# A change to a kernel

A Trainium2 kernel in raw Bass. Each change is traced through the code before it is run; then its result is given, and at the end why.

## The inputs

From the reference program:

~~~python
D_MODEL = 1024
BATCH = 1
SEQ = 1024
DEPTH = 2
DEC_BATCH = 8
DEC_SEQ = 4
PAST_LEN = 512
PAGE_SIZE = 128
N_EVEN = (DEPTH + 1) // 2
N_ODD = DEPTH // 2
RET_H = 4
RET_DK = 128
RET_DV = 128
RET_CHUNK = 128
ROPE_BASE = 10000.0
ATT_H = 4
ATT_DH = 128
ATT_BLOCK = 128
IDX_H = 8
IDX_DIM = 64
TOPK_MAX = 256
REL_BUCKETS = 32
REL_MAX_DIST = 128
POOL_WINDOWS = (2, 4, 8, 16)
POOL_GROUPS = 4
POOL_DIM = D_MODEL // 2
POOL_GC = POOL_DIM // POOL_GROUPS
POOL_PAST = 15
D_INNER = D_MODEL // 2
SSM_P = 64
SSM_H = D_INNER // SSM_P
SSM_G = 2
SSM_N = 128
CONV_W = 4
CONV_DIM = D_INNER + 2 * SSM_G * SSM_N
SSD_CHUNK = 128
FF_DIM = -(-8 * D_MODEL // (3 * 256)) * 256
EPS = 1e-6
EVEN_SPLITS = (RET_H * RET_DK, RET_H * RET_DK, RET_H * RET_DV, RET_H * RET_DV,
               ATT_H * ATT_DH, ATT_H * ATT_DH, ATT_H * ATT_DH, IDX_H * IDX_DIM, IDX_DIM, IDX_H)
EVEN_PROJ = sum(EVEN_SPLITS)
ODD_SPLITS = (POOL_DIM, D_INNER, CONV_DIM, SSM_H)
ODD_PROJ = sum(ODD_SPLITS)
~~~

The reference program's inputs, by name, type and shape:

~~~text
x_prompt: float32 [1, 1024, 1024]
x_sample: float32 [8, 4, 1024]
cache_k: float32 [1, 40, 128, 4, 128]
cache_v: float32 [1, 40, 128, 4, 128]
cache_kidx: float32 [1, 40, 128, 64]
state_ret: float32 [1, 8, 4, 128, 128]
state_pool: float32 [1, 8, 15, 512]
state_conv: float32 [1, 8, 3, 1024]
state_ssm: float32 [1, 8, 8, 64, 128]
page_table: int32 [8, 4]
norm_mix: float32 [2, 1024]
norm_ffn: float32 [2, 1024]
w_in_even: float32 [1, 1024, 4168]
w_out_even: float32 [1, 1024, 1024]
q_norm: float32 [1, 128]
k_norm: float32 [1, 128]
rel_bias: float32 [32, 4]
w_in_odd: float32 [1, 1024, 2056]
w_out_odd: float32 [1, 1024, 1024]
pool_w: float32 [1, 4, 128, 128]
pool_scale: float32 [1, 512]
conv_w: float32 [1, 4, 1024]
conv_b: float32 [1, 1024]
dt_bias: float32 [1, 8]
a_log: float32 [1, 8]
d_skip: float32 [1, 8]
ssm_norm: float32 [1, 512]
w_gate: float32 [2, 1024, 2816]
w_up: float32 [2, 1024, 2816]
w_down: float32 [2, 2816, 1024]
~~~

## The kernel

This version passes the check below. Parts that the changes do not touch are left out, as marked.

~~~python
import math
from contextlib import ExitStack
import numpy as np
import concourse.bass as bass
from concourse import mybir
F32 = mybir.dt.float32
F32R = mybir.dt.float32r
I32 = mybir.dt.int32
U32 = mybir.dt.uint32
ALU = mybir.AluOpType
ACT = mybir.ActivationFunctionType
AX = mybir.AxisListType
P = 128
D = 1024
KD = D // P
SEQ = 1024
NB, NT = 8, 4
NS = NB * NT
T = SEQ + NS
# ... lines 20 to 32 left out
PW = 512
# ... lines 34 to 36 left out
CW = 4
CD = 1024
# ... lines 39 to 119 left out
def build_program(nc, ins, outs, const_dram, place, kept):
    with ExitStack() as whole:
        g = Room()
        g.nc = nc
        g.ins, g.outs = ins, outs
# ... lines 125 to 128 left out
        g.sem = new_semaphore
        g.slot_sems = lambda name, n: [new_semaphore(f"{name}{i}") for i in range(n)]
        g.ps = whole.enter_context(nc.psum_tensor("ps", [P, 8, 512], F32))
# ... lines 132 to 135 left out
        def scratch(name, shape):
            return nc.dram_tensor(name, shape, F32).ap()
# ... lines 138 to 141 left out
        def room(stack, name, shape, dt=F32, side=None):
            return stack.enter_context(nc.sbuf_tensor(name, shape, dt, side=side))
        g.room = room
# ... lines 145 to 190 left out
def stage_load(g):
# ... lines 192 to 194 left out
    with ExitStack() as st:
        ring = g.room(st, "x_rows", [P, 3, D])
        block = st.enter_context(nc.Block())
        @block.sync
        def _(sp):
            sp.dma_start(g.cst[:, :], g.const_dram[:, 0:g.kept]).then_inc(consts_in, 16)
            for t in range(TILES):
                if t >= 3:
                    sp.wait_ge(rows_turned, 2 * (t - 2))
                src = g.ins["x_prompt"][0, t * P:(t + 1) * P, :] if t < SMP else \
                    g.ins["x_sample"].rearrange("b t d -> (b t) d")
                sp.dma_start(ring[0:rows(t), t % 3, :], src).then_inc(rows_in[t % 3], 16)
        @block.gpsimd
        def _(pool):
            for n, (w, l) in enumerate((("norm_mix", 0), ("norm_mix", 1), ("norm_ffn", 0), ("norm_ffn", 1))):
                with nc.allow_non_contiguous_dma("a vector of 1024 across the partitions"):
                    pool.dma_start(g.gain[:, n, :], g.ins[w][l].rearrange("(k p) -> p k", p=P)).then_inc(gains_in, 16)
            pool.wait_ge(gains_in, 64)
# ... lines 213 to 227 left out
        def _(dve):
            for n in range(2 * TILES):
                t, half = n // 2, n % 2
                dve.wait_ge(rows_turned, n + 1)
                dve.tensor_copy(g.xt[:, 4 * half:4 * half + 4, t * P:t * P + rows(t)],
                                g.ps[:, n % 4, :].rearrange("p (k i) -> p k i", k=4)[:, :, 0:rows(t)]
                                ).then_inc(rows_placed, 1)
# ... lines 235 to 239 left out
        n_scalar, n_tensor, n_vector, _ = split_norm(g, which, tag, sq, total[:, :])
        block = st.enter_context(g.nc.Block())
        @block.sync
        def _(sp):
            if spill:
                for k in range(KD):
                    sp.dma_start(g.xt_spill[:, k, :], g.xt[:, k, :]).then_inc(spilled, 16)
                sp.wait_ge(spilled, 16 * KD)
        @block.scalar
        def _(act):
            n_scalar(act)
        @block.tensor
        def _(pe):
            n_tensor(pe)
        @block.vector
        def _(dve):
            n_vector(dve)
def stage_index(g):
    nc = g.nc
    w_in, w_rounded, w_split = g.slot_sems("ix_weights", 2), g.sem("ix_rounded"), g.sem("ix_split")
# ... lines 260 to 262 left out
    projected, copied = g.sem("ix_projected"), g.sem("ix_copied")
    stored = g.sem("ix_stored")
    scored, rectified, weighted = g.sem("ix_scored"), g.sem("ix_rectified"), g.sem("ix_weighted")
    pages_turned, pages_placed = g.sem("ix_turned"), g.sem("ix_placed")
    chain = g.sem("ix_chain")
# ... lines 268 to 272 left out
    with ExitStack() as st:
# ... lines 274 to 293 left out
        block = st.enter_context(nc.Block())
# ... lines 295 to 318 left out
        def _(pool):
            pool.memset(qz[:, :, :, :, :], 0.0).then_inc(placed_rows, 1)
            pool.wait_ge(table_in, 16)
            pool.tensor_scalar(ids[:, :], table[:, :], float(PAGE), g.c("page_row"), ALU.mult, ALU.add
                               ).then_inc(placed_rows, 1)
            pool.wait_ge(placed_rows, 2)
            for n in range(NB * NPAGE):
                for c in range(2):
                    pool.indirect_dma_start(out=pages[:, n, c, :], out_offset=None, in_=key_rows,
                                            in_offset=bass.IndirectOffsetOnAxis(ap=ids[:, n:n + 1], axis=0)
                                            ).then_inc(w_pages, 16)
# ... lines 330 to 428 left out
        def _(dve):
            done = [0]
            def link(op):
                done[0] += 1
                op.then_inc(chain, 1)
                dve.wait_ge(chain, done[0])
# ... lines 435 to 503 left out
def stage_project_even(g):
    nc = g.nc
    projected, copied = g.sem("pe_projected"), g.sem("pe_copied")
    w_in, w_rounded, w_split = g.sem("pe_weights"), g.sem("pe_rounded"), g.sem("pe_split")
    stored = g.slot_sems("pe_stored", 4)
    found, replaced = g.sem("pe_found"), g.sem("pe_replaced")
    with ExitStack() as st:
# ... lines 511 to 515 left out
        block = st.enter_context(nc.Block())
# ... lines 517 to 566 left out
        def _(pool):
            for n in range(EVEN_TM * KD):
                m, k = n // KD, n % KD
                pool.wait_ge(w_rounded, n + 1)
                pool.tensor_tensor(wl[:, m % 2, k, :], w[:, k, :], wh[:, m % 2, k, :].bitcast(F32), ALU.subtract
                                   ).then_inc(w_split, 1)
        @block.vector
        def _(dve):
            done = [0, 0]
# ... lines 576 to 591 left out
def stage_retention(g):
# ... lines 593 to 598 left out
    turned, copied, scored, masked, made, state = (g.sem(f"rt_{n}") for n in
                                                   ("turned", "copied", "scored", "masked", "made", "state"))
    s_turned, s_copied, s_laid, s_scored, s_masked, s_made, s_out, s_kv, s_kv_read = (
        g.sem(f"rt_s_{n}") for n in ("turned", "copied", "laid", "scored", "masked", "made", "out", "kv", "kv_read"))
    gated, mixed, placed, state_out, chain = (g.sem(f"rt_{n}") for n in
                                              ("gated", "mixed", "placed", "state_out", "chain"))
    rms_ready, root_ready = g.sem("rt_rms"), g.sem("rt_root")
    with ExitStack() as st:
# ... lines 607 to 624 left out
        block = st.enter_context(nc.Block())
        ident = g.c("ident")
# ... lines 627 to 629 left out
        def src(m):
            return g.proj[m, 0:SEQ, :].rearrange("(c p) n -> p c n", p=P)
        def rotate(engine, which, link):
            buf, decay, done = ((q, "ret_q", q_rotated), (k, "ret_k", k_rotated))[which]
# ... lines 634 to 636 left out
            def group(n):
# ... lines 638 to 641 left out
                first, second = part[:, :, :, 0, :], part[:, :, :, 1, :]
# ... lines 643 to 675 left out
        def _(pool):
            done = [0]
            def link(op):
                done[0] += 1
                op.then_inc(k_chain, 1)
                pool.wait_ge(k_chain, done[0])
# ... lines 682 to 799 left out
        def _(dve):
            done = [0]
            def link(op):
                done[0] += 1
                op.then_inc(chain, 1)
                dve.wait_ge(chain, done[0])
# ... lines 806 to 853 left out
def stage_attention_prep(g):
    nc = g.nc
    zeroed, q_in, k_in, v_in, small_in = (g.sem(f"ap_{n}") for n in ("zeroed", "q_in", "k_in", "v_in", "small_in"))
    rms, root, chain = g.sem("ap_rms"), g.sem("ap_root"), g.sem("ap_chain")
    normed_q, normed_k, stored = g.sem("ap_normed_q"), g.sem("ap_normed_k"), g.sem("ap_stored")
    turned, placed = g.sem("ap_turned"), g.sem("ap_placed")
    bias_made, bias_read, bias_out, hank_in = (g.sem(f"ap_bias_{n}") for n in ("made", "read", "out", "in"))
    with ExitStack() as st:
# ... lines 862 to 868 left out
        block = st.enter_context(nc.Block())
# ... lines 870 to 896 left out
        def _(pool):
            for buf in (q, k, g.va):
                pool.memset(buf[:, SMP, :], 0.0).then_inc(zeroed, 1)
# ... lines 900 to 915 left out
        def _(act):
            act.wait_ge(bias_made, 1)
            act.copy(row[:, :], g.ps[0:H, 7, 0:384]).then_inc(bias_read, 1)
            for n in range(2):
                act.wait_ge(rms, n + 1)
                act.activation(ms[:, n, :], ms[:, n, :], ACT.Sqrt).then_inc(root, 1)
            for n, (which, t) in enumerate(jobs):
                act.wait_ge(turned, n + 1)
                act.copy((g.qt, g.kt)[which][:, :, t * P:t * P + rows(t)],
                         g.ps[:, n % 4, :].rearrange("p (h i) -> p h i", h=H)[:, :, 0:rows(t)]).then_inc(placed, 1)
        @block.vector
        def _(dve):
            done = [0]
            def link(op):
                done[0] += 1
                op.then_inc(chain, 1)
                dve.wait_ge(chain, done[0])
# ... lines 933 to 936 left out
            for n, (buf, arrived, normed) in enumerate(((k, k_in, normed_k), (q, q_in, normed_q))):
# ... lines 938 to 941 left out
                dve.tensor_scalar(ms[:, n, :], ms[:, n, :], 1.0 / P, EPS, ALU.mult, ALU.add).then_inc(rms, 1)
# ... lines 943 to 956 left out
def stage_attention_prompt(g):
    nc = g.nc
    logits, summed, negated, powered, total, scaled = (g.sem(f"at_{n}") for n in
                                                       ("logits", "masked", "negated", "powered", "total", "scaled"))
    turned, copied, made, placed = (g.sem(f"at_{n}") for n in ("turned", "copied", "made", "placed"))
    units = [(t, h) for t in range(SMP) for h in range(H)]
    with ExitStack() as st:
# ... lines 964 to 968 left out
        block = st.enter_context(nc.Block())
# ... lines 970 to 974 left out
        def _(sp):
            with nc.allow_non_contiguous_dma("a small table"):
                sp.dma_start(table[:, :], g.ins["page_table"].rearrange("b n -> (b n)").partition_broadcast(P)
                             ).then_inc(table_in, 16)
        @block.gpsimd
        def _(pool):
            pool.wait_ge(table_in, 16)
            pool.tensor_scalar(g.ids[:, :], table[:, :], float(PAGE), g.c("page_row"), ALU.mult, ALU.add
                               ).then_inc(ids_ready, 1)
            pool.wait_ge(ids_ready, 1)
            for b in range(HELD):
                gather_pages(g, pool, "cache_k", b, g.k_in[b])
# ... lines 987 to 989 left out
        def _(pe):
            def logit(n):
                t, h = units[n]
                b0 = 2 * (n % 2)
                if n >= 2:
                    pe.wait_ge(summed, n - 1)
# ... lines 996 to 1004 left out
            def turn(n, m):
                t, h = units[n]
                pe.wait_ge(scaled, n + 1)
                for j0 in range(0, t + 1, 4):
# ... lines 1009 to 1013 left out
                    last.then_inc(turned, 1)
# ... lines 1015 to 1033 left out
        def _(act):
            def drain(n, m):
# ... lines 1036 to 1038 left out
                for j0 in range(0, t + 1, 4):
                    nb = min(4, t + 1 - j0)
                    act.wait_ge(turned, m + 1)
# ... lines 1042 to 1053 left out
        def _(dve):
# ... lines 1055 to 1057 left out
            def mask(n):
# ... lines 1059 to 1063 left out
                if n >= 3:
                    dve.wait_ge(turned, banks(n - 2))
                dve.tensor_tensor_reduce(lg[:, n % 3, 0:keys], two, chosen, 1.0, -3e38, ALU.add, ALU.max,
                                         stat[:, n % 3, 0:1]).then_inc(summed, 1)
                dve.wait_ge(summed, n + 1)
# ... lines 1069 to 1088 left out
def stage_attention_sample(g):
    nc = g.nc
    cleared, rb_in = g.sem("as_cleared"), g.sem("as_rb_in")
    k_in, v_in = g.k_in, g.slot_sems("as_v_in", NB)
    laid, turned, placed, logits = (g.sem(f"as_{n}") for n in ("laid", "turned", "placed", "logits"))
    masked, negated, powered, scaled = (g.sem(f"as_{n}") for n in ("masked", "negated", "powered", "scaled"))
    p_turned, p_placed, made, chain = (g.sem(f"as_{n}") for n in ("p_turned", "p_placed", "made", "chain"))
    ptz_cleared, out_read, out_turned = g.sem("as_ptz_cleared"), g.sem("as_out_read"), g.sem("as_out_turned")
    with ExitStack() as st:
# ... lines 1098 to 1108 left out
        block = st.enter_context(nc.Block())
        @block.sync
        def _(sp):
            with nc.allow_non_contiguous_dma("small tables"):
                for t in range(NT):
                    sp.dma_start(rb[32 * t:32 * t + 32, :], g.ins["rel_bias"]).then_inc(rb_in, 16)
        @block.gpsimd
        def _(pool):
            pool.memset(qz[:, :, :, :, :, :], 0.0).then_inc(cleared, 1)
            for n in range(HELD, 2 * NB):
                before = n - HELD
                if before < NB:
                    pool.wait_ge(turned, H * (before + 1))
                else:
                    pool.wait_ge(made, before - NB + 1)
                if n < NB:
                    gather_pages(g, pool, "cache_k", n, k_in[n])
                else:
                    gather_pages(g, pool, "cache_v", n - NB, v_in[n - NB])
        @block.tensor
        def _(pe):
# ... lines 1130 to 1135 left out
            for b in range(NB):
                pe.wait_ge(k_in[b], 16 * NPAGE)
                for h in range(H):
# ... lines 1139 to 1144 left out
                    last.then_inc(turned, 1)
# ... lines 1146 to 1157 left out
            pe.transpose(g.ps[0:NS, 7, 0:P], lg[:, PAST:KEYS], g.c("ident")).then_inc(p_turned, 1)
# ... lines 1159 to 1171 left out
        def _(act):
            for n in range(NB * H):
                b, h = n // H, n % H
                act.wait_ge(turned, n + 1)
                if b >= 2:
                    act.wait_ge(logits, b - 1)
                act.copy(kts[:, b % 2, h, :], g.ps[:, n % 4, :]).then_inc(placed, 1)
            act.wait_ge(negated, 1)
            act.activation(lg[:, :], lg[:, :], ACT.Exp, bias=stat[:, 1:2], accum_out=stat[:, 2:3]
                           ).then_inc(powered, 1)
        @block.vector
        def _(dve):
            done = [0]
            def link(op):
                done[0] += 1
                op.then_inc(chain, 1)
                dve.wait_ge(chain, done[0])
# ... lines 1189 to 1191 left out
            dve.wait_ge(cleared, 1)
# ... lines 1193 to 1218 left out
def stage_project_out(g, weight, tag, reload):
    nc = g.nc
    x_in, made, added = (g.sem(f"{tag}_{n}") for n in ("stream", "made", "added"))
    w_in, w_rounded, w_split = g.slot_sems(f"{tag}_weights", 2), g.sem(f"{tag}_w_rounded"), g.sem(f"{tag}_w_split")
    rounded, split = g.sem(f"{tag}_rounded"), g.sem(f"{tag}_split")
    with ExitStack() as st:
# ... lines 1225 to 1227 left out
        block = st.enter_context(nc.Block())
        @block.sync
        def _(sp):
            for m in range(KD):
                if m >= 2:
                    sp.wait_ge(w_split, m - 1)
                sp.dma_start(w[:, m % 2, :].rearrange("p (k n) -> p k n", k=KD),
                             weight[:, m * P:(m + 1) * P].rearrange("(k p) n -> p k n", p=P)
                             ).then_inc(w_in[m % 2], 16)
        @block.gpsimd
        def _(pool):
            if reload:
                for k in range(KD):
                    pool.dma_start(g.xt[:, k, :], g.xt_spill[:, k, :]).then_inc(x_in, 16)
        @block.tensor
        def _(pe):
            for m in range(KD):
                pe.wait_ge(w_split, m + 1)
                if m >= 2:
                    pe.wait_ge(added, m - 1)
                for k in range(KD):
                    if m == 0:
                        pe.wait_ge(split, k + 1)
                    cols = slice(k * P, (k + 1) * P)
                    last = split_passes(g, pe, 4 * (m % 2), wh[:, m % 2, cols], wl[:, m % 2, cols], g.hh[:, k, :],
                                        g.hl[:, k, :], k == 0, k == KD - 1)
                last.then_inc(made, 1)
        @block.scalar
        def _(act):
            def high(m):
                act.wait_ge(w_in[m % 2], 16 * (m // 2 + 1))
                if m >= 2:
                    act.wait_ge(made, m - 1)
                act.copy(wh[:, m % 2, :], w[:, m % 2, :]).then_inc(w_rounded, 1)
            act.copy(g.hh[:, 0, :], g.ht[:, 0, :]).then_inc(rounded, 1)
            high(0)
            for k in range(1, KD):
                act.copy(g.hh[:, k, :], g.ht[:, k, :]).then_inc(rounded, 1)
            for m in range(1, KD):
                high(m)
        @block.vector
        def _(dve):
# ... lines 1270 to 1280 left out
            for m in range(KD):
# ... lines 1282 to 1287 left out
                dve.tensor_tensor(xv, g.ps[:, 4 * (m % 2):4 * (m % 2) + 3, 0:THIRD], xv, ALU.add).then_inc(added, 1)
def split_norm(g, which, tag, sq, total):
    squared, added, summed, mean_ready, root_ready, inverted = (
        g.sem(f"{tag}_{n}") for n in ("squared", "added", "summed", "mean", "root", "inverse"))
    scaled, rounded, normed = g.sem(f"{tag}_scaled"), g.sem(f"{tag}_rounded"), g.sem(f"{tag}_normed")
    def scalar(act):
# ... lines 1294 to 1299 left out
        for k in range(KD):
            act.wait_ge(scaled, k + 1)
            act.copy(g.hh[:, k, :], sq[:, k % 2, :]).then_inc(rounded, 1)
    def tensor(pe):
# ... lines 1304 to 1307 left out
        last.then_inc(summed, 1)
    def vector(dve):
        for k in range(KD):
# ... lines 1311 to 1313 left out
            else:
                dve.wait_ge(added, k)
                dve.tensor_tensor(total, total, sq[:, k % 2, :], ALU.add).then_inc(added, 1)
        dve.wait_ge(summed, 1)
        dve.tensor_scalar(total.rearrange("p (c n) -> p c n", c=3), g.ps[:, 0:3, 0:THIRD], 1.0 / D, EPS,
                          ALU.mult, ALU.add).then_inc(mean_ready, 1)
# ... lines 1320 to 1335 left out
def split_passes(g, pe, b0, weight_high, weight_low, high, low, first, final, out_rows=P):
# ... lines 1337 to 1341 left out
def stage_ffn(g, layer):
# ... lines 1343 to 1353 left out
    with ExitStack() as st:
# ... lines 1355 to 1361 left out
        block = st.enter_context(nc.Block())
# ... lines 1363 to 1375 left out
        def _(sp):
            def load(kind, x, first=False):
                if not first:
                    sp.wait_ge(split[kind], x)
                if kind == "D":
                    c, half = x
                    src = source["D"][bass.ds(c * 2 * P, 2 * P), half * 512:(half + 1) * 512]
                    sp.dma_start(raw["D"].rearrange("p (k n) -> p k n", k=2),
                                 src.rearrange("(k p) n -> p k n", p=P)).then_inc(raw_in["D"], 16)
# ... lines 1385 to 1454 left out
        def _(act):
            def high(kind, x, first=False):
# ... lines 1457 to 1459 left out
                act.copy(wh[kind][:, :], raw[kind]).then_inc(rounded[kind], 1)
            def activate(f, first=False):
# ... lines 1462 to 1464 left out
                act.activation(thirds(gate), g.ps[:, 0:3, 0:THIRD], ACT.Silu).then_inc(silu, 1)
            def hid(par, half, f):
                act.wait_ge(joined, f + 1)
                act.copy(hidh[:, par, half, :], prod).then_inc(hid_high, 1)
# ... lines 1469 to 1490 left out
        def _(dve):
# ... lines 1492 to 1507 left out
            def add(c, half):
                for m in range(4):
                    dve.wait_ge(made["D"], 8 * c - 7 + 4 * half + m)
                    xv = thirds(g.xt[:, 4 * half + m, :])
                    dve.tensor_tensor(xv, g.ps[:, 3 * (m % 2):3 * (m % 2) + 3, 0:THIRD], xv, ALU.add
                                      ).then_inc(added, 1)
            def chunk(c, par):
# ... lines 1515 to 1518 left out
                join(2 * c, first=at(c, 0))
                low("U", 2 * c + 1)
                hid(par, 0, 2 * c)
                if not at(c, 0):
                    add(c, 0)
# ... lines 1524 to 1530 left out
                if not at(c, 0):
                    add(c, 1)
# ... lines 1533 to 1536 left out
            for half in range(2):
                low("D", 2 * CHUNKS - 2 + half)
                add(CHUNKS, half)
def stage_store(g):
    nc = g.nc
    turned, copied, stored = g.sem("out_turned"), g.sem("out_copied"), g.slot_sems("out_stored", 4)
    with ExitStack() as st:
        ring = g.room(st, "out_rows", [P, 4, 512])
        block = st.enter_context(nc.Block())
        @block.tensor
        def _(pe):
            for n in range(2 * TILES):
                t, half = n // 2, n % 2
                if n >= 4:
                    pe.wait_ge(copied, n - 3)
                for k in range(4):
                    last = pe.transpose(g.ps[0:rows(t), n % 4, k * P:(k + 1) * P],
                                        g.xt[:, 4 * half + k, t * P:t * P + rows(t)], g.c("ident"))
                last.then_inc(turned, 1)
        @block.vector
        def _(dve):
            for n in range(2 * TILES):
                t = n // 2
                dve.wait_ge(turned, n + 1)
                if n >= 4:
                    dve.wait_ge(stored[n % 4], 16 * (n // 4))
                dve.tensor_copy(ring[0:rows(t), n % 4, :], g.ps[0:rows(t), n % 4, :]).then_inc(copied, 1)
        @block.sync
        def _(sp):
            for n in range(2 * TILES):
                t, half = n // 2, n % 2
                sp.wait_ge(copied, n + 1)
                dst = g.outs["y_prompt"][0, t * P:(t + 1) * P, half * 512:(half + 1) * 512] if t < SMP else \
                    g.outs["y_sample"].rearrange("b t d -> (b t) d")[:, half * 512:(half + 1) * 512]
                sp.dma_start(dst, ring[0:rows(t), n % 4, :]).then_inc(stored[n % 4], 16)
            for slot in range(4):
                sp.wait_ge(stored[slot], 16 * len(range(slot, 2 * TILES, 4)))
XW = CW - 1 + SEQ + NB * (CW - 1 + NT)
UW = PPAST + SEQ
def stage_odd(g, keep):
    with ExitStack() as st:
        g.z = g.room(st, "od_z", [P, TILES, 512], F32, "right")
        g.dt = g.room(st, "od_dt", [P, TILES, SH], F32, "right")
        g.xb = g.room(st, "od_xb", [P, CD // P, XW], F32, "right")
        with ExitStack() as pool_room:
            g.up = g.room(pool_room, "od_up", [P, 4, UW], F32, "right")
            g.us = g.room(pool_room, "od_us", [P, 4, PPAST + NT, NB], F32, "right")
            with ExitStack() as normed:
                g.halves(normed, "odd")
                stage_norm(g, 1, "n2")
# ... lines 1587 to 1593 stand in the diff
def stage_odd_project(g):
    nc = g.nc
    made, copied = g.sem("op_made"), g.sem("op_copied")
    w_in, w_rounded, w_split = (g.sem(f"op_{n}") for n in ("weights", "rounded", "split"))
# ... lines 1598 to 1606 stand in the diff
    def width(m):
        return P if m < NF - 1 else SH
    with ExitStack() as st:
        w = g.room(st, "op_w", [P, KD * P])
        wh = g.room(st, "op_wh", [P, 2, KD * P], F32R)
        wl = g.room(st, "op_wl", [P, 2, KD * P], F32R)
# ... lines 1613 to 1618 stand in the diff
            for m in range(NF):
                if m >= 1:
                    sp.wait_ge(w_split, m)
                with nc.allow_non_contiguous_dma("the last block has eight columns"):
                    sp.dma_start(w[:, 0:KD * width(m)].rearrange("p (k n) -> p k n", k=KD),
                                 weight[:, first_col(m):first_col(m) + width(m)].rearrange("(k p) n -> p k n", p=P)
                                 ).then_inc(w_in, 16)
# ... lines 1626 to 1637 stand in the diff
                pe.wait_ge(copied, m + 1)
                for b in range(3):
                    n = 3 * (m - ZF) + b
                    if n >= 2:
                        pe.wait_ge(placed, n - 1)
                    for t in range(4 * b, min(4 * b + 4, TILES)):
                        at = (t - 4 * b) * P
                        last = pe.transpose(g.ps[0:rows(t), 3 + 4 * (n % 2), at:at + width(m)],
                                            zt[0:width(m), t * P:t * P + rows(t)],
                                            g.c("ident")[0:width(m), 0:width(m)])
                    last.then_inc(turned, 1)
            for m in range(NF):
# ... lines 1650 to 1654 left out
                    last = split_passes(g, pe, 4 * (m % 2), wh[:, m % 2, cols], wl[:, m % 2, cols], g.hh[:, k, :],
                                        g.hl[:, k, :], k == 0, k == KD - 1, width(m))
                last.then_inc(made, 1)
                if m == 4:
                    pe.wait_ge(hist_in, 32)
                    for n in range(12):
                        if n >= 2:
                            pe.wait_ge(hist_placed, n - 1)
                        src, r = (hu[:, n * P:(n + 1) * P], UROWS) if n < 4 else (hx[:, (n - 4) * P:(n - 3) * P], XROWS)
# ... lines 1664 to 1669 stand in the diff
        @block.scalar
        def _(act):
            def high(m):
                act.wait_ge(w_in, 16 * (m + 1))
# ... lines 1674 to 1679 stand in the diff
            for m in range(NF):
                act.wait_ge(made, m + 1)
                b0 = 4 * (m % 2)
                third = SEQ - 2 * THIRD
                if m < ZF:
                    if m < 4:
                        dst, at = g.up[:, m, :], PPAST
                        smp = g.us[:, m, PPAST:PPAST + NT, :]
                    else:
                        dst, at = g.xb[:, m - 4, :], CW - 1
                        smp = g.xb[:, m - 4, CW - 1 + SEQ:XW].rearrange("p (r b) -> p r b", b=NB)[:, CW - 1:, :]
                    act.copy(dst[:, at:at + 2 * THIRD].rearrange("p (c n) -> p c n", c=2), g.ps[:, b0:b0 + 2, 0:THIRD])
                    act.copy(dst[:, at + 2 * THIRD:at + SEQ], g.ps[:, b0 + 2, 0:third])
                    act.copy(smp, g.ps[:, b0 + 2, third:THIRD].rearrange("p (b t) -> p t b", b=NB)
# ... lines 1694 to 1706 stand in the diff
                dve.wait_ge(w_rounded, m + 1)
# ... lines 1708 to 1714 stand in the diff
                        dve.wait_ge(hist_turned, n + 1)
                        if n < 4:
                            dst = g.us[:, n, 0:PPAST, :]
                            src = g.ps[:, 3 + 4 * (n % 2), 0:UROWS].rearrange("p (b r) -> p r b", b=NB)
                        else:
# ... lines 1720 to 1728 stand in the diff
                for b in range(3):
                    n = 3 * (m - ZF) + b
                    dve.wait_ge(turned, n + 1)
                    at, tiles = (m - ZF) * P, slice(4 * b, min(4 * b + 4, SMP))
                    room = g.z[:, :, at:at + P] if m < NF - 1 else g.dt
                    src = g.ps[:, 3 + 4 * (n % 2), :].rearrange("p (t i) -> p t i", t=4)[:, :, 0:width(m)]
                    if b < 2:
                        dve.tensor_copy(room[:, tiles, :], src).then_inc(placed, 1)
                    else:
                        dve.tensor_copy(room[0:NS, SMP, :], src[0:NS, 0, :]).then_inc(placed, 1)
def stage_pool(g):
    nc = g.nc
    w_in, diff, mixed, placed = (g.sem(f"po_{n}") for n in ("weights", "diff", "mixed", "placed"))
    turned, copied, stored, chain = (g.sem(f"po_{n}") for n in ("turned", "copied", "stored", "chain"))
    with ExitStack() as st:
# ... lines 1744 to 1746 left out
        ssum = g.room(st, "po_ssum", [P, 2, PPAST + NT, NB])
        d = g.room(st, "po_d", [P, 2, T])
        tail = g.room(st, "po_tail", [NS, 2, PW])
        block = st.enter_context(nc.Block())
        @block.sync
        def _(sp):
            sp.dma_start(pw[:, :, :], g.ins["pool_w"][0].rearrange("g c d -> c g d")).then_inc(w_in, 16)
            with nc.allow_non_contiguous_dma("a vector of 512 across the partitions"):
                sp.dma_start(scale[:, :], g.ins["pool_scale"][0].rearrange("(g p) -> p g", p=P)).then_inc(w_in, 16)
            sp.dma_start(g.outs["pool_sample"][0][:, 0:PPAST - NT, :], g.ins["state_pool"][0][:, NT:PPAST, :]
                         ).then_inc(stored, 16)
            sp.wait_ge(copied, 2)
            sp.dma_start(g.outs["pool_prompt"][0, 0], tail[0:PPAST, 0, :]).then_inc(stored, 16)
            for t in range(NT):
                sp.dma_start(g.outs["pool_sample"][0][:, PPAST - NT + t, :], tail[t * NB:(t + 1) * NB, 1, :]
                             ).then_inc(stored, 16)
            sp.wait_ge(stored, 16 * (NT + 2))
        @block.tensor
        def _(pe):
            for m in range(4):
                pe.transpose(g.ps[0:PPAST, 6, m * P:(m + 1) * P], g.up[:, m, SEQ:UW], g.c("ident"))
                last = pe.transpose(g.ps[0:NS, 7, m * P:(m + 1) * P], g.us[:, m, PPAST:, :].rearrange("p t b -> p (t b)"),
                                    g.c("ident"))
            last.then_inc(turned, 1)
            pe.wait_ge(w_in, 32)
# ... lines 1772 to 1780 left out
        def _(act):
            act.wait_ge(turned, 1)
            act.copy(tail[0:PPAST, 0, :], g.ps[0:PPAST, 6, :]).then_inc(copied, 1)
            act.copy(tail[0:NS, 1, :], g.ps[0:NS, 7, :]).then_inc(copied, 1)
            act.wait_ge(w_in, 32)
            for m in range(4):
                act.wait_ge(mixed, m + 1)
                act.activation(g.ht[:, m, :].rearrange("p (c n) -> p c n", c=3),
                               g.ps[:, 3 * (m % 2):3 * (m % 2) + 3, 0:THIRD], ACT.Copy, scale=scale[:, m:m + 1]
                               ).then_inc(placed, 1)
        @block.vector
        def _(dve):
            done = [0]
            def link(op):
                done[0] += 1
                op.then_inc(chain, 1)
                dve.wait_ge(chain, done[0])
            for m in range(4):
# ... lines 1799 to 1802 left out
                src, ssrc = g.up[:, m, :], g.us[:, m, :, :]
                for s in range(m + 1):
# ... lines 1805 to 1807 left out
                    dve.tensor_tensor(dst[:, lo:UW], src[:, lo:UW], src[:, lo - sh:UW - sh], ALU.add)
                    link(dve.tensor_tensor(sdst[:, lo:, :], ssrc[:, lo:, :], ssrc[:, lo - sh:PPAST + NT - sh, :],
                                           ALU.add))
                    src, ssrc = dst, sdst
                head = g.c("pool_head")[:, m * PPAST:(m + 1) * PPAST]
                link(dve.tensor_tensor(src[:, PPAST:2 * PPAST], src[:, PPAST:2 * PPAST], head, ALU.mult))
                inv = 1.0 / 2 ** (m + 1)
                dve.tensor_tensor(d[:, m % 2, 0:PPAST], src[:, PPAST:2 * PPAST], g.up[:, m, PPAST:2 * PPAST],
                                  ALU.subtract)
                dve.scalar_tensor_tensor(out=d[:, m % 2, PPAST:SEQ], in0=src[:, 2 * PPAST:UW], scalar=inv,
                                         in1=g.up[:, m, 2 * PPAST:UW], op0=ALU.mult, op1=ALU.subtract)
# ... lines 1819 to 1888 stand in the diff
    turned, copied = g.sem("sd_turned"), g.sem("sd_copied")
    dt_abs, dt_exp, dt_one, dt_log, dt_ready = (g.sem(f"sd_dt_{n}") for n in ("abs", "exp", "one", "log", "ready"))
    cum, cum_ready, powers = g.sem("sd_cum"), g.sem("sd_cum_ready"), g.sem("sd_powers")
    spread_done, decay, weighted, xs, xs_w = (g.sem(f"sd_{n}") for n in ("spread", "decay", "weighted", "xs", "xs_w"))
    made, state, chain = g.sem("sd_made"), g.sem("sd_state"), g.sem("sd_chain")
    st_in, st_turned, st_placed = g.slot_sems("sd_st_in", 2), g.sem("sd_st_turned"), g.sem("sd_st_placed")
    s_laid, s_xw, s_up, s_new = (g.sem(f"sd_s_{n}") for n in ("laid", "xw", "up", "new"))
    tables_ready, cum_high, cum_split, negative = (g.sem(f"sd_{n}") for n in
                                                   ("tables", "cum_high", "cum_split", "negative"))
# ... lines 1898 to 1903 left out
    with ExitStack() as st:
# ... lines 1905 to 1913 left out
        csth = g.room(st, "sd_cst_high", [SH, T], F32R)
        cstl = g.room(st, "sd_cst_low", [SH, T], F32R)
# ... lines 1916 to 1932 left out
        block = st.enter_context(nc.Block())
        ident = g.c("ident")
        def heads(ap):
            return ap.rearrange("p (h e) -> p h e", h=SH)
        state_rows = g.ins["state_ssm"][0].rearrange("b h p n -> b (h p) n")
        out_rows = g.outs["ssm_sample"][0].rearrange("b h p n -> b (h p) n")
        @block.sync
        def _(sp):
            with nc.allow_non_contiguous_dma("small vectors"):
                for n, name in enumerate(("dt_bias", "a_log", "d_skip")):
                    sp.dma_start(rowv[:, n, :], g.ins[name][0].partition_broadcast(P)).then_inc(small_in, 16)
                sp.dma_start(gains[:, :], g.ins["ssm_norm"][0].rearrange("(k p) -> p k", p=P)).then_inc(small_in, 16)
# ... lines 1945 to 1948 left out
            for n in range(NB + 1):
                sp.wait_ge(o_copied, n + 1)
                dst = g.outs["ssm_prompt"][0, 0].rearrange("h p n -> (h p) n") if n == 0 else out_rows[n - 1]
# ... lines 1952 to 1955 left out
        def _(pool):
# ... lines 1957 to 1959 left out
            pool.memset(wend[:, SMP, :], 0.0).then_inc(cleared, 1)
            pool.tensor_copy(onesr[:, :], g.c("ones")[0:SH, :])
            pool.tensor_copy(identr[:, :], ident)
            pool.tensor_copy(causalr[:, :], g.c("causal"))
            pool.tensor_copy(newr[:, :], g.c("new_ok")[0:NS, :]).then_inc(tables_ready, 1)
            for q in range(2):
                pool.tensor_tensor(cz[:, q, :, :], spread(g.xb[:, CT + q, SEQ:T], 0, NB),
# ... lines 1967 to 1996 left out
        def _(pe):
            pe.wait_ge(cleared, 1)
            for t in range(TILES):
# ... lines 2000 to 2004 left out
                last.then_inc(turned, 1)
# ... lines 2006 to 2107 left out
        def _(act):
# ... lines 2109 to 2114 left out
            for t in range(TILES):
                act.wait_ge(turned, t + 1)
                act.copy(g.xtm[0:rows(t), t, :], g.ps[0:rows(t), 2 * (t % 2), :]).then_inc(copied, 1)
                act.copy(g.btm[0:rows(t), t, :], g.ps[0:rows(t), 2 * (t % 2) + 1, 0:256]).then_inc(copied, 1)
            act.activation(g.z[:, :, :], g.z[:, :, :], ACT.Silu).then_inc(gate_ready, 1)
# ... lines 2120 to 2135 left out
            for n in range(NB + 1):
# ... lines 2137 to 2141 left out
                act.copy(nat[:, n % 2, :, :].rearrange("p c n -> p (c n)"), g.ps[:, 6 + n % 2, :]).then_inc(o_copied, 1)
# ... lines 2143 to 2151 left out
        def _(dve):
            done = [0]
            def link(op):
                done[0] += 1
                op.then_inc(chain, 1)
                dve.wait_ge(chain, done[0])
# ... lines 2158 to 2162 left out
            dve.tensor_scalar(tmp[:, :, :], tmp[:, :, :], 1.0, None, ALU.add).then_inc(dt_one, 1)
# ... lines 2164 to 2174 left out
            dve.wait_ge(cleared, 1)
# ... lines 2176 to 2213 left out
            for c in range(TILES):
# ... lines 2215 to 2217 left out
                if c < SMP:
                    dve.wait_ge(updated, c + 1)
                    if c >= 1:
                        link(dve.tensor_tensor(heads(h0[:, :]), heads(h0[:, :]), spread(eend[:, c, :], 1, SP), ALU.mult))
                        dve.tensor_tensor(h0[:, :], g.ps[:, 5, :], h0[:, :], ALU.add).then_inc(state, 1)
# ... lines 2223 to 2227 left out
                if c >= 1:
                    link(dve.tensor_tensor(heads(t1[0:n, :]), heads(g.ps[0:n, 4, :]), spread(ex[0:n, c, :], 1, SP),
                                           ALU.mult))
                    dve.tensor_tensor(t1[0:n, :], g.ps[0:n, 3, :], t1[0:n, :], ALU.add).then_inc(y_read, 1)
# ... lines 2232 to 2242 left out
            for b in range(NB):
# ... lines 2244 to 2249 left out
                dve.tensor_tensor(hs[:, b, :], g.ps[:, b % 2, :], hs[:, b, :], ALU.add).then_inc(s_new, 1)
            dve.tensor_scalar(rs[:, :], rs[:, :], 1.0 / 256, EPS, ALU.mult, ALU.add).then_inc(rms, 1)
# ... lines 2252 to 2267 left out
def kernel(**inputs):
# ... lines 2269 to 2273 left out
    arrays, ins, outs = {}, {}, {}
    for name in _INS:
        a = _np.ascontiguousarray(inputs[name])
        arrays[f"in_{name}_dram"] = a
        ins[name] = nc.dram_tensor(f"in_{name}_dram", a.shape, _mybir.dt.from_np(a.dtype), kind="ExternalInput").ap()
# ... lines 2279 to 2281 left out
    for name, shape in _OUTS:
        outs[name] = nc.dram_tensor(f"out_{name}_dram", shape, _mybir.dt.float32, kind="ExternalOutput").ap()
# ... lines 2284 to 2286 left out
~~~

## The check

Each version is built for the chip and then run in the instruction-level simulator with its race detector on. The run must end, and the outputs must be finite and agree with the reference within bounds. A version can fail by a data race, a semaphore race, a deadlock, NaN or inf, wrong values, a read of memory that it has not written, or a refusal by the build. The simulator fills memory that was never written with NaN and refuses most reads of bytes that still belong to an earlier tile.

## Change 1, to the kernel above

~~~diff
--- before.py
+++ after.py
@@ -1587,7 +1587,6 @@
                 stage_odd_project(g)
             g.ht = g.room(keep, "ht_odd", [P, KD, T])
             stage_pool(g)
-        stage_conv(g)
         g.xtm = g.room(st, "od_xtm", [P, TILES, 512])
         g.btm = g.room(st, "od_btm", [P, TILES, 2 * SN])
         stage_ssd(g)
@@ -1598,9 +1597,13 @@
     hist_in, hist_turned, hist_placed, cleared = (g.sem(f"op_{n}") for n in
                                                   ("hist_in", "hist_turned", "hist_placed", "cleared"))
     turned, placed = g.sem("op_turned"), g.sem("op_placed")
+    taps_in, tail_turned, tail_copied, tail_stored = (g.sem(f"op_{n}") for n in
+                                                      ("taps", "tail_turned", "tail_copied", "tail_stored"))
+    summed, rectified, chain = g.sem("op_summed"), g.sem("op_silu"), g.sem("op_chain")
     weight = g.ins["w_in_odd"][0]
     NF = 17
     ZF = 12
+    MT = CD // P
     UROWS, XROWS = NB * PPAST, NB * (CW - 1)
     def first_col(m):
         return m * P if m < 4 else ODD_XBC + (m - 4) * P if m < ZF else ODD_Z + (m - ZF) * P if m < NF - 1 else ODD_DT
@@ -1613,6 +1616,9 @@
         hu = g.room(st, "op_hu", [UROWS, PW])
         zt = g.room(st, "op_zt", [P, T])
         hx = zt[0:XROWS, 0:CD]
+        tail = zt[0:XW - SEQ, 0:CD]
+        taps = g.room(st, "op_taps", [P, MT, CW + 1])
+        acc = g.z[:, :, :].rearrange("p t n -> p (t n)")[:, 0:2 * T].rearrange("p (s n) -> p s n", s=2)
         block = st.enter_context(nc.Block())
         @block.sync
         def _(sp):
@@ -1626,12 +1632,24 @@
                 if m == 1:
                     sp.dma_start(hu[:, :], g.ins["state_pool"][0].rearrange("b r c -> (b r) c")).then_inc(hist_in, 16)
                     sp.dma_start(hx, g.ins["state_conv"][0].rearrange("b r c -> (b r) c")).then_inc(hist_in, 16)
+                    with nc.allow_non_contiguous_dma("vectors of 1024 across the partitions"):
+                        for j in range(CW):
+                            sp.dma_start(taps[:, :, j], g.ins["conv_w"][0][j].rearrange("(k p) -> p k", p=P)
+                                         ).then_inc(taps_in, 16)
+                        sp.dma_start(taps[:, :, CW], g.ins["conv_b"][0].rearrange("(k p) -> p k", p=P)
+                                     ).then_inc(taps_in, 16)
         @block.gpsimd
         def _(pool):
             pool.memset(g.up[:, :, 0:PPAST], 0.0)
             pool.memset(g.xb[:, :, 0:CW - 1], 0.0)
             pool.memset(g.z[:, SMP, :], 0.0)
             pool.memset(g.dt[:, SMP, :], 0.0).then_inc(cleared, 1)
+            pool.wait_ge(tail_copied, MT)
+            pool.dma_start(g.outs["conv_prompt"][0, 0], tail[0:CW - 1, :]).then_inc(tail_stored, 16)
+            for t in range(1, NT):
+                first = CW - 1 + (CW - 1 + t) * NB
+                pool.dma_start(g.outs["conv_sample"][0][:, t - 1, :], tail[first:first + NB, :]).then_inc(tail_stored, 16)
+            pool.wait_ge(tail_stored, 16 * NT)
         @block.tensor
         def _(pe):
             def turn(m):
@@ -1664,6 +1682,15 @@
                         pe.transpose(g.ps[:, 3 + 4 * (n % 2), 0:r], src, g.c("ident")[0:r, 0:r]
                                      ).then_inc(hist_turned, 1)
                     pe.wait_ge(hist_placed, 12)
+                if 5 <= m < 5 + MT:
+                    i = m - 5
+                    pe.wait_ge(copied, m)
+                    if i >= 2:
+                        pe.wait_ge(tail_copied, i - 1)
+                    pe.transpose(g.ps[0:XW - SEQ, 3 + 4 * (i % 2), 0:P], g.xb[:, i, SEQ:XW], g.c("ident")
+                                 ).then_inc(tail_turned, 1)
+                if m == ZF:
+                    pe.wait_ge(tail_copied, MT)
                 if m > ZF:
                     turn(m - 1)
             turn(NF - 1)
@@ -1674,6 +1701,11 @@
                 if m >= 2:
                     act.wait_ge(made, m - 1)
                 act.copy(wh[:, m % 2, 0:KD * width(m)], w[:, 0:KD * width(m)]).then_inc(w_rounded, 1)
+            def store_tail(i):
+                if i == 0:
+                    act.wait_ge(hist_turned, 12)
+                act.wait_ge(tail_turned, i + 1)
+                act.copy(tail[:, i * P:(i + 1) * P], g.ps[0:XW - SEQ, 3 + 4 * (i % 2), 0:P]).then_inc(tail_copied, 1)
             high(0)
             high(1)
             act.wait_ge(cleared, 1)
@@ -1694,13 +1726,19 @@
                              ).then_inc(copied, 1)
                 else:
                     if m == ZF:
-                        act.wait_ge(hist_turned, 12)
+                        store_tail(MT - 1)
+                        act.wait_ge(tail_stored, 16 * NT)
                     else:
                         act.wait_ge(turned, 3 * (m - ZF))
                     act.copy(zt[0:width(m), :].rearrange("p (c n) -> p c n", c=3),
                              g.ps[0:width(m), b0:b0 + 3, 0:THIRD]).then_inc(copied, 1)
                 if m + 2 < NF:
                     high(m + 2)
+                if 5 <= m < 4 + MT:
+                    store_tail(m - 5)
+                if 6 <= m < 6 + MT:
+                    act.wait_ge(summed, m - 5)
+                    act.activation(g.xb[:, m - 6, 0:T], acc[:, m % 2, :], ACT.Silu).then_inc(rectified, 1)
         @block.vector
         def _(dve):
             def low(m):
@@ -1708,7 +1746,33 @@
                 part = slice(0, KD * width(m))
                 dve.tensor_tensor(wl[:, m % 2, part], w[:, part], wh[:, m % 2, part].bitcast(F32), ALU.subtract
                                   ).then_inc(w_split, 1)
-            for m in range(7):
+            done = [0]
+            def link(op):
+                done[0] += 1
+                op.then_inc(chain, 1)
+                dve.wait_ge(chain, done[0])
+            def convolve(i):
+                dve.wait_ge(copied, i + 5)
+                if i == 0:
+                    dve.wait_ge(hist_placed, 12)
+                if i >= 2:
+                    dve.wait_ge(rectified, i - 1)
+                out, souts = acc[:, i % 2, 0:SEQ], acc[:, i % 2, SEQ:T].rearrange("p (b t) -> p t b", b=NB)
+                sample = g.xb[:, i, CW - 1 + SEQ:XW].rearrange("p (r b) -> p r b", b=NB)
+                for j in range(CW):
+                    tap = taps[:, i, j:j + 1]
+                    src, ssrc = g.xb[:, i, j:j + SEQ], sample[:, j:j + NT, :]
+                    if j == 0:
+                        dve.tensor_scalar(out, src, tap, taps[:, i, CW:CW + 1], ALU.mult, ALU.add)
+                        link(dve.tensor_scalar(souts, ssrc, tap, taps[:, i, CW:CW + 1], ALU.mult, ALU.add))
+                    else:
+                        dve.scalar_tensor_tensor(out=out, in0=src, scalar=tap, in1=out, op0=ALU.mult, op1=ALU.add)
+                        last = dve.scalar_tensor_tensor(out=souts, in0=ssrc, scalar=tap, in1=souts, op0=ALU.mult,
+                                                        op1=ALU.add)
+                        if j < CW - 1:
+                            link(last)
+                last.then_inc(summed, 1)
+            for m in range(6):
                 low(m)
                 if m == 5:
                     for n in range(12):
@@ -1720,9 +1784,12 @@
                             dst = g.xb[:, n - 4, CW - 1 + SEQ:XW].rearrange("p (r b) -> p r b", b=NB)[:, 0:CW - 1, :]
                             src = g.ps[:, 3 + 4 * (n % 2), 0:XROWS].rearrange("p (b r) -> p r b", b=NB)
                         dve.tensor_copy(dst, src).then_inc(hist_placed, 1)
-            for m in range(7, ZF + 2):
+            dve.wait_ge(cleared, 1)
+            dve.wait_ge(taps_in, 16 * (CW + 1))
+            for m in range(6, ZF + 2):
                 low(m)
-            dve.wait_ge(cleared, 1)
+                convolve(m - 6)
+            dve.wait_ge(rectified, MT)
             for m in range(ZF, NF):
                 if m + 2 < NF:
                     low(m + 2)
@@ -1819,70 +1886,6 @@
                 dve.scalar_tensor_tensor(out=d[:, m % 2, SEQ:T].rearrange("p (b t) -> p t b", b=NB),
                                          in0=ssrc[:, PPAST:, :], scalar=inv, in1=g.us[:, m, PPAST:, :],
                                          op0=ALU.mult, op1=ALU.subtract).then_inc(diff, 1)
-def stage_conv(g):
-    nc = g.nc
-    w_in, turned, copied, stored = (g.sem(f"cv_{n}") for n in ("weights", "turned", "copied", "stored"))
-    summed, rectified, chain = g.sem("cv_summed"), g.sem("cv_silu"), g.sem("cv_chain")
-    MT = CD // P
-    with ExitStack() as st:
-        taps = g.room(st, "cv_taps", [P, MT, CW + 1])
-        acc = g.room(st, "cv_acc", [P, 2, T])
-        tail = g.room(st, "cv_tail", [NS, 2, CD])
-        block = st.enter_context(nc.Block())
-        @block.sync
-        def _(sp):
-            with nc.allow_non_contiguous_dma("vectors of 1024 across the partitions"):
-                for j in range(CW):
-                    sp.dma_start(taps[:, :, j], g.ins["conv_w"][0][j].rearrange("(k p) -> p k", p=P)
-                                 ).then_inc(w_in, 16)
-                sp.dma_start(taps[:, :, CW], g.ins["conv_b"][0].rearrange("(k p) -> p k", p=P)).then_inc(w_in, 16)
-            sp.wait_ge(copied, 2)
-            sp.dma_start(g.outs["conv_prompt"][0, 0], tail[0:CW - 1, 0, :]).then_inc(stored, 16)
-            for t in range(1, NT):
-                sp.dma_start(g.outs["conv_sample"][0][:, t - 1, :], tail[t * NB:(t + 1) * NB, 1, :]).then_inc(stored, 16)
-            sp.wait_ge(stored, 16 * NT)
-        def sample(m):
-            return g.xb[:, m, CW - 1 + SEQ:XW].rearrange("p (r b) -> p r b", b=NB)
-        @block.tensor
-        def _(pe):
-            for m in range(MT):
-                pe.transpose(g.ps[0:CW - 1, m // 4, (m % 4) * P:(m % 4 + 1) * P], g.xb[:, m, SEQ:SEQ + CW - 1],
-                             g.c("ident"))
-                last = pe.transpose(g.ps[0:NS, 2 + m // 4, (m % 4) * P:(m % 4 + 1) * P], g.xb[:, m, SEQ + (CW - 1) * (NB + 1):XW], g.c("ident"))
-            last.then_inc(turned, 1)
-        @block.scalar
-        def _(act):
-            act.wait_ge(turned, 1)
-            act.copy(tail[0:CW - 1, 0, :].rearrange("p (c n) -> p c n", c=2), g.ps[0:CW - 1, 0:2, :]).then_inc(copied, 1)
-            act.copy(tail[0:NS, 1, :].rearrange("p (c n) -> p c n", c=2), g.ps[0:NS, 2:4, :]).then_inc(copied, 1)
-            for m in range(MT):
-                act.wait_ge(summed, m + 1)
-                act.activation(g.xb[:, m, 0:T], acc[:, m % 2, :], ACT.Silu).then_inc(rectified, 1)
-        @block.vector
-        def _(dve):
-            done = [0]
-            def link(op):
-                done[0] += 1
-                op.then_inc(chain, 1)
-                dve.wait_ge(chain, done[0])
-            dve.wait_ge(w_in, 16 * (CW + 1))
-            for m in range(MT):
-                if m >= 2:
-                    dve.wait_ge(rectified, m - 1)
-                out, souts = acc[:, m % 2, 0:SEQ], acc[:, m % 2, SEQ:T].rearrange("p (b t) -> p t b", b=NB)
-                for j in range(CW):
-                    tap = taps[:, m, j:j + 1]
-                    src, ssrc = g.xb[:, m, j:j + SEQ], sample(m)[:, j:j + NT, :]
-                    if j == 0:
-                        dve.tensor_scalar(out, src, tap, taps[:, m, CW:CW + 1], ALU.mult, ALU.add)
-                        link(dve.tensor_scalar(souts, ssrc, tap, taps[:, m, CW:CW + 1], ALU.mult, ALU.add))
-                    else:
-                        dve.scalar_tensor_tensor(out=out, in0=src, scalar=tap, in1=out, op0=ALU.mult, op1=ALU.add)
-                        last = dve.scalar_tensor_tensor(out=souts, in0=ssrc, scalar=tap, in1=souts, op0=ALU.mult,
-                                                        op1=ALU.add)
-                        if j < CW - 1:
-                            link(last)
-                last.then_inc(summed, 1)
 def stage_ssd(g):
     nc = g.nc
     small_in, cleared = g.sem("sd_small"), g.sem("sd_cleared")
~~~

### Trace

1. The diff, hunk by hunk.
 - `stage_odd` drops `stage_conv(g)`.
 - `stage_odd_project` gains semaphores `taps_in`, `tail_turned`, `tail_copied`, `tail_stored`, `summed`, `rectified`, `chain`, and `MT = 8`.
 - New views: `tail` is `zt[0:59, 0:1024]`, and `acc` is the first 2112 floats per partition of `g.z`. A new room `taps` is [128, 8, 5].
 - Sync loads five tap vectors at m == 1.
 - Pool stores the tail by four DMAs.
 - Tensor transposes `g.xb[:, i, SEQ:XW]` into bank 3 or 7 for m = 5 to 12, and waits at m == ZF.
 - Scalar gains `store_tail` and the Silu for m = 6 to 13.
 - Vector gains `convolve(m - 6)` for m = 6 to 13, then `dve.wait_ge(rectified, MT)`.
 - `stage_conv` is deleted.

2. Shapes. XW = 3 + 1024 + 8 * 7 = 1083, so XW - SEQ = 59. Rows 0 to 2 of the tail hold the last three prompt columns. Sample row r, batch b stands at 3 + 8r + b. `first = CW - 1 + (CW - 1 + t) * NB` gives 35, 43, 51 for t = 1, 2, 3, and the last slice ends at 59. The rows match what the removed stage stored.

3. Does `acc` in `g.z` collide with the memset of `g.z[:, SMP, :]`? That memset covers floats 4096 to 4607 of 4608, and `acc` covers 0 to 2111. There is no overlap. Vector also waits on `cleared`, which orders the zeroed pad of `g.xb` before the first convolution reads it.

4. Does `tail` overwrite `hx`, which shares `zt`? `store_tail(0)` first runs `act.wait_ge(hist_turned, 12)`, and the twelfth history transpose is the last read of `hx`. Matmuls complete in program order by the Trainium skill's tensor engine page, so all twelve reads are done. At m == ZF, scalar waits `tail_stored` 64 before writing `zt`, and pool's four DMAs sum to 64. Closed.

5. Bank use. Projections take banks 0 to 2 and 4 to 6. Tail transposes take 3 and 7. History used those banks earlier, and tensor waits `hist_placed` 12 at m == 4. For i >= 2, `pe.wait_ge(tail_copied, i - 1)` frees the bank of i - 2. Before the first `turn`, m == ZF waits `tail_copied` 8. Nothing collides here.

6. Is `g.xb[:, i, 0:T]` overwritten by Silu while still read? The tail transpose reads columns 1024 to 1082 and Silu writes up to 1055, so they overlap. For i = 0, `store_tail(0)` in scalar's m = 5 waits `tail_turned` 1, and Silu 0 is at m = 6. For i = 7, the wait is at m = 12 and Silu at m = 13. Vector's reads are covered by `act.wait_ge(summed, m - 5)`, which the last tap raises. `acc` slots are reused after `rectified` i - 1. All closed.

7. Sources of new reads. Block i is projected at m = i + 4, whose copy brings `copied` to i + 5. `convolve(i)` waits i + 5 and tensor waits `copied` m = i + 5. `taps` is waited at 16 * 5 = 80, the five DMAs. Two pointer scalars in the first `tensor_scalar` are both fp32 and so share a dtype, as the vector state page of the Trainium skill requires.

8. Progress of the queues, first trips. Vector's m = 6: `low(6)` needs `w_rounded` 7, from `high(6)` at the end of scalar's m = 4. `convolve(0)` needs `copied` 5. Scalar's m = 6 runs `high(8)`, which needs `low(7)`, issued after `convolve(0)`; then `store_tail(1)`, then `summed` 1. These advance.

9. A middle trip. Vector's m = 10: `convolve(4)` waits `rectified` 3, which scalar raises at the end of its m = 8. Scalar's m = 8 needs `high(10)`, so `low(9)`, and `summed` 3, both from vector before this point. It advances.

10. Scalar's m = 12. It waits `made` 13, then `store_tail(7)` needs `tail_turned` 8. Tensor's m = 12 issues that transpose after the projection and before its own wait on `tail_copied` 8. Pool then stores, `tail_stored` reaches 64, `zt` is written and `copied` becomes 13. `high(14)` needs `w_split` 14, from `low(13)` in vector's m = 13, which follows `convolve(6)`; that needs only `rectified` 5. Scalar then waits `summed` 7 and raises `rectified` to 7.

11. The boundary at m = 13. Does the eighth Silu come before something that needs it? In scalar's m = 13 the branch is `else: act.wait_ge(turned, 3 * (m - ZF))`, that is `turned` 3. The Silu at m = 13, the only one that brings `rectified` to 8, stands at the end of the same trip, after that wait.

12. Who raises `turned` to 3? Tensor's m = 13 calls `turn(12)`, with n = 0, 1, 2. For n = 2 the line `if n >= 2: pe.wait_ge(placed, n - 1)` asks for `placed` 1. So `turned` stops at 2 until vector places once.

13. Who raises `placed`? Only vector's final loop, `for m in range(ZF, NF)`, and just before it stands the new `dve.wait_ge(rectified, MT)`, asking for 8. Vector finishes `convolve(7)` with `summed` 8 (it needs `copied` 12 and `rectified` 6, both met), then blocks with `rectified` at 7. The ring is closed: scalar awaits `turned` 3, tensor awaits `placed` 1, vector awaits `rectified` 8, which scalar would raise only later. No other printed line raises any of the three.

14. Could the timing avoid it? Each of the three waits stands unconditionally in its queue before the increment the next one needs, so no schedule escapes. Before it, the added accesses were found ordered in steps 3 to 7, so no race is met first. The added room is 160 bytes per partition. The forecast is a deadlock, certain on every schedule, in the odd projection between blocks 12 and 13.

Verdict before the run: it deadlocks (chance of passing: 3 in 100).

### Result

The version deadlocked.

~~~text
DeadlockException: Deadlock detected!
simulate(): machine quiescent with 8 timeline(s) still parked — deadlock:
  Core 0: ACT waits for PE, PE waits for DVE, DVE waits for ACT.
  The program has branches, so an instruction said to be still to come may never run.
  Core 0: ACT is stuck at I-14092 (TensorCopy, kernel.py:1733): op_turned (Sem119) is 2 and must be >= 3. PE I-13687 (Matmult, kernel.py:1663) would add 1, but PE is stuck at it; 12 more instructions would add to it.
  Core 0: PE is stuck at I-13687 (Matmult, kernel.py:1663): op_placed (Sem120) is 0 and must be >= 1. DVE I-14273 (TensorCopy, kernel.py:1803) would add 1, but comes 2 instructions after I-14270, where DVE is stuck; 14 more instructions would add to it.
  Core 0: DVE is stuck at I-14270 (EventSemaphore, just before kernel.py:1747): op_silu (Sem126) is 7 and must be >= 8. ACT I-14097 (Activation, kernel.py:1741) would add 1, but comes 3 instructions after I-14092, where ACT is stuck.
  Core 0: PL is stuck at I-14320 (EventSemaphore, just after kernel.py:1651): barrier_Pool_Activation_PE_DVE_SP_gather (Sem96) is 0 and must be >= 4. SP I-14317 (Drain, just before kernel.py:1820) would add 1, but comes 3 instructions after I-12579, where SP is stuck; 31 more instructions would add to it.
  Core 0: SP is stuck at I-12579 (DMACopy, kernel.py:1629): op_split (Sem114) is 14 and must be >= 15. DVE I-14271 (TensorTensor, kernel.py:1747) would add 1, but comes 1 instruction after I-14270, where DV
~~~

## Trying a fix

Steps 11 to 13 found this ring: ACT awaits `op_turned` 3 at 2, PE awaits `op_placed` 1 at 0, DVE awaits `op_silu` 8 at 7. DVE's wait must stay because `acc` lies in `g.z`; the eighth Silu has to precede ACT's wait. The message is cut in the SP entry.

~~~diff
--- before.py
+++ after.py
@@ -1730,4 +1730,7 @@
                         act.wait_ge(tail_stored, 16 * NT)
                     else:
+                        if m == ZF + 1:
+                            act.wait_ge(summed, MT)
+                            act.activation(g.xb[:, MT - 1, 0:T], acc[:, (MT - 1) % 2, :], ACT.Silu).then_inc(rectified, 1)
                         act.wait_ge(turned, 3 * (m - ZF))
                     act.copy(zt[0:width(m), :].rearrange("p (c n) -> p c n", c=3),
@@ -1737,5 +1740,5 @@
                 if 5 <= m < 4 + MT:
                     store_tail(m - 5)
-                if 6 <= m < 6 + MT:
+                if 6 <= m < 5 + MT:
                     act.wait_ge(summed, m - 5)
                     act.activation(g.xb[:, m - 6, 0:T], acc[:, m % 2, :], ACT.Silu).then_inc(rectified, 1)
~~~

The end-of-trip branch now gives seven Silus, and the eighth runs before `turned` 3 is awaited. Its `summed` 8 needs `copied` 12, `rectified` 6 and `w_rounded` 14, all raised by the end of ACT's m = 11. `store_tail(7)` in m = 12 still precedes its write. DVE then places, PE finishes `turn(12)`, and the old rhythm resumes. The remaining risk is a fault after this point that the deadlock hid. Chance of passing: 92 in 100.

The patched version passed the check.

The pass confirms that the eighth Silu may run before the wait on `turned` 3 and that no later fault was hidden; it was not run on a chip. The patch cures the fault and gives up no part of the change. In trip m = 13 scalar's copy into `zt` and `high(15)` now follow `summed` 8. The end of trip m = 12 would also serve, by the printed lines. The two hunks were tested only together.

## Why change 1 failed

The rule comes from the code: where queues wait in a ring, each meets its wait before the increment that the next queue needs, and no schedule can break it. Before the change the Silus stood in `stage_conv`, in a block of their own. The `turned` that scalar awaited in front of them was that stage's own semaphore, raised by transposes that wait for nothing from vector.

A second ring lies behind the one that the trace names. `high(15)` also precedes the Silu at the end of trip m = 13. It waits for its load, which sync holds until `w_split` 15; that comes from `low(14)`, after vector's blocked wait. Removing the wait on `turned` alone would have left this ring. The patch puts the Silu ahead of that wait, and so ahead of `high(15)` too. What still stands before it in the trip, the wait on `made` 14, needs `w_split` 14 from `low(13)`, which vector issues before `convolve(7)`, and `tail_copied` 8, which scalar raised in its m = 12.

A chip would hang as well (not run); the Trainium skill's hang page names unsatisfiable semaphore waits as a cause.

The trace in hindsight. Steps 11 to 13 decided it, and they hold. Step 13 names only one ring; it leaves out that `high(15)` would hold scalar before the eighth Silu too, through `low(14)`. The failing run stopped in this stage, so it settled nothing about the later trips and stages. The pass of the patched version, with only the eighth Silu moved, supports the orderings closed in steps 3 to 7.

To carry over. When a loop on one engine is given a delayed operation at the end of its trip, and another engine then waits for all of those operations, check the last trip: list every wait that stands before the last operation, and see whether any needs something that the other engine does only after its own wait.
